# A change to a kernel

A Trainium2 kernel in raw Bass. Each change is traced through the code before it is run; then its result is given, and at the end why.

## The inputs

From the reference program:

~~~python
D_MODEL = 1024
BATCH = 1
SEQ = 256
DEPTH = 2
CONF_WIDTH = 512
CONF_KERNEL = 31
SSM_D_INNER = 1024
SSM_HEADDIM = 64
SSM_HEADS = SSM_D_INNER // SSM_HEADDIM
SSM_GROUPS = 2
SSM_STATE = 128
SSM_CONV = 4
SSM_CHUNK = 128
SSM_XBC = SSM_D_INNER + 2 * SSM_GROUPS * SSM_STATE
ATTN_HEADS = 8
ATTN_HEAD_DIM = 64
ATTN_WIDTH = ATTN_HEADS * ATTN_HEAD_DIM
MOBA_BLOCK = 256
MOBA_TOPK = 3
MOBA_Q_CHUNK = 64
FFN_DENSE = 2816
N_EXPERTS = 8
MOE_TOPK = 2
FFN_EXPERT = 3584
N_BRANCHES = 3
EPS = 1e-6
IN_SPLITS = (2 * CONF_WIDTH, SSM_D_INNER, SSM_XBC, SSM_HEADS, 3 * ATTN_WIDTH, N_BRANCHES * D_MODEL)
IN_WIDTH = 2 * CONF_WIDTH + SSM_D_INNER + SSM_XBC + SSM_HEADS + 3 * ATTN_WIDTH + N_BRANCHES * D_MODEL
kernel_name = 'hybrid_conformer_ssd_moba_moe_block'
~~~

The reference program's inputs, by name, type and shape:

~~~text
x: float32 [1, 256, 1024]
c: float32 [1, 1024]
norm1_w: float32 [2, 1024]
norm2_w: float32 [2, 1024]
ada_w: float32 [2, 1024, 6144]
ada_b: float32 [2, 6144]
w_in: float32 [2, 1024, 8208]
conf_conv_w: float32 [2, 31, 512]
conf_conv_b: float32 [2, 512]
conf_ln_w: float32 [2, 512]
conf_ln_b: float32 [2, 512]
conf_out: float32 [2, 512, 1024]
ssm_conv_w: float32 [2, 4, 1536]
ssm_conv_b: float32 [2, 1536]
ssm_dt_bias: float32 [2, 16]
ssm_A_log: float32 [2, 16]
ssm_D: float32 [2, 16]
ssm_norm_w: float32 [2, 1024]
ssm_out: float32 [2, 1024, 1024]
attn_out: float32 [2, 512, 1024]
mix_out: float32 [2, 1024, 1024]
ffn_w_gate: float32 [1, 1024, 2816]
ffn_w_up: float32 [1, 1024, 2816]
ffn_w_down: float32 [1, 2816, 1024]
moe_router_w: float32 [1, 1024, 8]
moe_router_b: float32 [1, 8]
moe_w_gate: float32 [1, 8, 1024, 3584]
moe_w_up: float32 [1, 8, 1024, 3584]
moe_w_down: float32 [1, 8, 3584, 1024]
final_norm_w: float32 [1024]
~~~

## The kernel

This version passes the check below. Parts that the changes do not touch are left out, as marked.

~~~python
import concourse.bass as bass
from concourse import mybir
from contextlib import ExitStack
P = 128
D_MODEL, SEQ, DEPTH = 1024, 256, 2
KT = D_MODEL // P
TT = SEQ // P
CONF_WIDTH, CONF_TAPS = 512, 31
CT = CONF_WIDTH // P
HEADS_S, GROUPS = 16, 2
DI = 1024
XT = 12
SSM_TAPS = 4
HEADS_A, DH = 8, 64
IN_WIDTH = 8208
DT_COL = 3584
FFN_DENSE, FFN_EXPERT, EXPERTS = 2816, 3584, 8
# ... lines 18 to 30 left out
HALF, QUARTER = 64, 32
# ... lines 32 to 51 left out
    plan, last, fills, nxt = {}, {}, [0] * SLOTS, 0
# ... lines 53 to 59 left out
        last[slot] = key
    return order, plan, last, fills
def expert_units():
# ... lines 63 to 68 left out
    return order, {key: n for n, key in enumerate(order)}
def trunk(nc, x_cols, c_cols, par_cols, final_rows, ada_units, dense_units, moe_units, out):
    fp32, i32 = mybir.dt.float32, mybir.dt.int32
    ALU, ACT, AX = mybir.AluOpType, mybir.ActivationFunctionType, mybir.AxisListType
# ... lines 73 to 76 left out
    with ctx:
        def sb(name, shape, dt=fp32):
            return ctx.enter_context(nc.sbuf_tensor(name, shape, dt))
        def sem(name):
            return ctx.enter_context(nc.semaphore(name))
# ... lines 82 to 97 left out
        ones = sb("ones", [P, P])
        triu = sb("triu", [P, P])
        striu = sb("striu", [P, P])
# ... lines 101 to 108 left out
        token_slot = sb("token_slot", [P, 2, TT])
        token_gate = sb("token_gate", [P, 2, TT])
# ... lines 111 to 120 left out
        cntf = sb("cntf", [1, EXPERTS + 2])
        cnt = sb("cnt", [1, EXPERTS + 2], i32)
        turn = sb("turn", [1, EXPERTS], i32)
        ps = ctx.enter_context(nc.psum_tensor("ps", [P, 8, 512], fp32))
# ... lines 125 to 145 left out
        xg = hT
        xg_all = proj[:, 16:36, :].rearrange("p a n -> p (a n)").rearrange("p (k n) -> p k n", k=KT)
# ... lines 148 to 150 left out
        h_tm = xg_all[:, :, 5 * P - 2 * P:].rearrange("p m (t n) -> p t m n", t=TT)
        p_early = proj[:, 38:40, :]
# ... lines 153 to 155 left out
        slots = proj[:, 42:44, :].rearrange("p a n -> p (a n)")
        slot_rows = proj[:, 46:48, :]
        gate_rows = cbm.rearrange("p g t n -> p (g t n)").rearrange("p (a n) -> p a n", a=2)
# ... lines 159 to 182 left out
        rt = cdec[:, :, :].rearrange("p a b -> p (a b)")[:, 0:20 * TT * EXPERTS].rearrange(
# ... lines 184 to 188 left out
        order_c = swap[:, 192:256].rearrange("p (a b) -> p a b", a=8)
# ... lines 190 to 248 left out
        zs_s = sem("z_silu")
        vt_s = sem("v_transposed")
        vtm_s = sem("v_tm_ready")
        sc_s = sem("scores_mm")
        msk_s = sem("scores_masked")
        mx_s = sem("scores_max")
        ex_s = sem("scores_exp")
        pr_s = sem("probs_ready")
        ptr_s = sem("probs_transposed")
        pte_s = sem("probs_T_ready")
        pv_s = sem("pv_mm")
        ao_s = sem("attn_ready")
        xst_s = sem("xs_transposed")
        xse_s = sem("xs_tm_ready")
        ac_s = sem("acum_mm")
        acs_s = sem("acum_ready")
        dcy_s = sem("decay_ready")
        cb_s = sem("cb_mm")
        cbm_s = sem("cb_masked")
        xd_s = sem("xdt_ready")
        stt_s = sem("state_mm")
        prev_s = sem("state_ready")
        bc_s = sem("acum_bcast_mm")
        seg_s = sem("seg_ready")
        ls_s = sem("lmat_exp")
        lm_s = sem("lmat_ready")
        y_s = sem("y_mm")
        yz_s = sem("y_gated")
        gsq_s = sem("group_squares")
        gst_s = sem("group_sums")
        gv_s = sem("group_var")
        gsd_s = sem("group_sd")
        gn_s = sem("group_normed")
        gate_s = sem("gates_sigmoid")
        om_s = sem("out_mm")
        mg_s = sem("merge_step")
        htr_s = sem("h_transposed")
        htm_s = sem("h_tm_ready")
        lg_s = sem("logits_mm")
        mk_s = sem("masks_ready")
# ... lines 289 to 294 stand in the diff
        pl_s = sem("late_gather_matrix")
        xg_s = sem("expert_tokens_ready")
        row_s = sem("token_rows_mm")
        rows_s = sem("token_rows_ready")
        gate1_s = sem("token_gates_ready")
        pk_s = sem("scatter_picks")
        pg_s = sem("scatter_matrix")
        c_s = sem("aux_bank_mm")
        cf_s = sem("aux_bank_free")
        gu_s = sem("gate_up_mm")
        sil_s = sem("silu_ready")
        hm_s = sem("h_mid_ready")
        dn_s = sem("down_mm")
        ye_s = sem("y_evacuated")
        fin_s = sem("final_rows_mm")
        mrow_s = sem("modulation_rows_mm")
        mrows_s = sem("modulation_rows_ready")
        ym_s = sem("last_y_modulated")
        fw_s = sem("final_weight_loaded")
        fsq_s = sem("final_squares")
        fvar_s = sem("final_var")
        fsd_s = sem("final_sd")
        o_s = sem("out_ready")
        od_s = sem("out_stored")
        vst = sem("vector_step")
        CV0 = 1
        HM0 = 2
        DN0 = 2
        CF0 = 2
        def released(key):
            kind, l, a = key
            if kind == "w":
                return proj_s, W_CHUNKS * l + a + 1
            if kind == "conf":
                return om_s, 16 * l + 2 * a + 2
            if kind == "attn":
                return om_s, 16 * l + 4 + 2 * a + 2
            if kind == "ssm":
                return om_s, 16 * l + 8 + a + 1
# ... lines 334 to 351 left out
        def y_bank(tile, t0, rows, c):
            if rows == P:
                return ps[:, 2 + 2 * tile + c, :], slice(512 * c, 512 * (c + 1))
            width, bank = 8 * rows, 4 if tile else 2 + t0 // HALF
            return ps[rows * c:rows * (c + 1), bank, 0:width], slice(width * c, width * (c + 1))
# ... lines 357 to 389 left out
        def expert_loop(eng, expert, finish=None):
# ... lines 391 to 404 left out
            places, to_form = {}, {}
            if finish is not None:
                with nc.body(tail, valid_engines=own):
                    passed = on(index, 1, EXPERTS)
                    def place(size):
                        if size != SIZES[0]:
                            places[size] = eng.mark_branch_hint_location()
                            return
                        with eng.If(passed > EXPERTS - 1):
                            places[None] = eng.mark_branch_hint_location()
# ... lines 415 to 425 left out
            for size, at in places.items():
# ... lines 427 to 447 left out
        def _(sp):
            for i, a in enumerate(ADA_ORDER):
# ... lines 450 to 452 left out
            for i, key in enumerate(ORDER):
# ... lines 454 to 490 left out
            sp.wait_ge(xg_s, KT * (EXPERTS + 1))
# ... lines 492 to 498 left out
        def _(pool):
# ... lines 500 to 504 left out
            g.memset(ones[:, :], 1.0).then_inc(pcst, 1)
# ... lines 506 to 508 left out
            g.affine_select(out=triu[:, :], in_=ones[:, :], compare_op=ALU.is_ge, fill=0.0, base=0,
                            pattern=[[1, P]], channel_multiplier=-1).then_inc(cst_s, 1)
            g.affine_select(out=striu[:, :], in_=ones[:, :], compare_op=ALU.is_gt, fill=0.0, base=0,
                            pattern=[[1, P]], channel_multiplier=-1).then_inc(cst_s, 1)
            for c0 in (0, 256):
                g.affine_select(out=amask[:, c0:c0 + P], in_=amask[:, c0:c0 + P], compare_op=ALU.is_ge, fill=NEG,
# ... lines 515 to 529 left out
            for n in range(ADA_FIRST, DEPTH * ADA_CHUNKS):
# ... lines 531 to 539 left out
                last = g.tensor_tensor(w, w, ccol[:, :].unsqueeze(2).broadcast_to([P, KT, 256]), ALU.mult)
                for half_k in (4, 2, 1):
# ... lines 542 to 544 left out
                    dst = w[:, 0:half_k, :] if half_k > 1 else aacc(n // ADA_CHUNKS, a).unsqueeze(1)
# ... lines 546 to 551 left out
        def _(pe):
# ... lines 553 to 563 left out
            def ada_column_sums(q):
                pe.wait_ge(aev_s, q + 1)
                for j in range(4):
                    col = 4 * (ADA_ORDER[2 * q] // 2) + j
                    last = mm(ps[:, 7 if col >= KT else 0, col:col + 1], asum[:, q % 2, j * P:(j + 1) * P], ones[:, 0:1],
                              start=True, stop=True)
                last.then_inc(asum_s, 1)
            def narrow_partials(w, width, ready=None):
                for k in range(KT):
                    c = k % 4
                    if ready:
                        ready(k)
# ... lines 576 to 585 left out
            def norm_sums(ni):
                for k in range(KT):
# ... lines 588 to 590 left out
                    last = mm(ps[:, 2, 0:SEQ], ones[:, :], sq[:, tile, :], start=(k == 0), stop=(k == KT - 1))
# ... lines 592 to 643 left out
            def pv(l, h):
# ... lines 645 to 647 left out
                c0, p0 = (h // 2) % 2 * SEQ, DH * (h % 2)
                mm(ps[p0:p0 + DH, 7, c0:c0 + SEQ], v_tm[:, 0, h * DH:(h + 1) * DH], pT[:, h % 2, 0:SEQ],
                   start=True, stop=False)
                mm(ps[p0:p0 + DH, 7, c0 + P:c0 + SEQ], v_tm[:, 1, h * DH:(h + 1) * DH], pT[:, h % 2, SEQ:384],
                   start=False, stop=True).then_inc(pv_s, 1)
            def acum_bcast(l, k):
# ... lines 654 to 656 left out
                for r in range(4):
                    h = 4 * hb + r
                    last = mm(ps[:, 3 + k % 2, r * P:(r + 1) * P], dts[:, 4, cc, h:h + 1].broadcast_to([P, P]),
                              triu[:, :], start=True, stop=True)
                last.then_inc(bc_s, 1)
            def y_batch(l, k):
# ... lines 663 to 666 left out
                for r in range(4):
                    h = 4 * hb + r
                    p0, c0 = DH * (h % 2), (r // 2) * SEQ + cc * P
                    dst = ps[p0:p0 + DH, 5 + hb % 2, c0:c0 + P]
# ... lines 671 to 692 left out
            def gate_up(g_slot, u_slot, j, x_src, n, first=False):
                for w, c0 in ((g_slot, 0), (u_slot, SEQ)):
                    if first and w == g_slot:
                        continue
                    for k in range(KT):
                        last = mm(ps[:, j, c0:c0 + n], wide(w)[:, k, j * P:(j + 1) * P], x_src[:, k, 0:n],
# ... lines 699 to 710 left out
            for l in range(DEPTH):
# ... lines 712 to 746 left out
                for k in range(CT):
                    last = mm(ps[:, 2, 0:SEQ], ones[:, :], cacc[:, k, :], start=(k == 0), stop=(k == CT - 1))
# ... lines 749 to 767 left out
                mm(ps[:, 2, 368:384], ones[:, :], dts[:, 4, 0, :], start=True, stop=True).then_inc(ac_s, 1)
# ... lines 769 to 771 left out
                for k in range(CT):
                    last = mm(ps[:, 2, 0:SEQ], ones[:, :], csq[:, k, :], start=(k == 0), stop=(k == CT - 1))
# ... lines 774 to 818 left out
                for idx in range(4):
# ... lines 820 to 826 left out
                    if idx == 2:
# ... lines 828 to 830 left out
                        for g in range(GROUPS):
                            for k in range(4):
                                last = mm(ps[:, 7, g * SEQ:(g + 1) * SEQ], ones[:, :], ysq[:, 4 * g + k, :],
# ... lines 834 to 851 left out
                if l == 0:
# ... lines 853 to 863 left out
                        if g:
                            dsl, dn = slot_of(("d", 0, g - 1))
                            pe.wait_ge(full[dsl], dn)
                            pe.wait_ge(hm_s, HM0 + 2 * g)
                            down(dsl, (g - 1) % 2, SEQ, g == 1, False)
                        if g:
                            ada_transpose(1, g - 1)
                    dsl, dn = slot_of(("d", 0, GD - 1))
                    pe.wait_ge(full[dsl], dn)
                    pe.wait_ge(hm_s, HM0 + 2 * GD)
                    down(dsl, (GD - 1) % 2, SEQ, False, True)
                    for q in range(GD - 1, ADA_CHUNKS // 2):
                        ada_transpose(1, q)
                    pe.wait_ge(ye_s, 1)
                    pe.wait_ge(ared_s, ADA_CHUNKS - ADA_FIRST // 2)
                    for m in range(KT):
                        pe.wait_ge(cf_s, m + 1)
                        for t in range(TT):
                            last = nc.tensor.transpose(ps[:, 6 + m % 2, t * P:(t + 1) * P],
                                                       ysb[:, t, m * P:(m + 1) * P], ident[:, :])
                        last.then_inc(c_s, 1)
            for m in range(KT):
                last = mm(ps[:, 4 + m // 4, (m % 4) * P:(m % 4 + 1) * P],
                          modc[:, 40 + m:41 + m].broadcast_to([P, P]), ident[:, :], start=True, stop=True)
            last.then_inc(mrow_s, 1)
            pe.wait_ge(mrows_s, 2)
            def turn(m):
                for t in range(TT):
                    last = nc.tensor.transpose(ps[:, 3 + 2 * t + m // 4, (m % 4) * P:(m % 4 + 1) * P],
                                               hT[:, m, t * P:(t + 1) * P], ident[:, :])
                    if m == KT - 1:
                        last.then_inc(htr_s, 1)
            def tile_ready(k):
                pe.wait_ge(h_s, 3 * KT + k + 1)
                if k:
                    turn(k - 1)
            narrow_partials(rw, EXPERTS, tile_ready)
            turn(KT - 1)
            narrow_sums(DEPTH, EXPERTS).then_inc(lg_s, 1)
# ... lines 903 to 936 stand in the diff
            def x_rows(t):
                for m in range(KT):
                    mm(out_bank(t, m // 4)[:, (m % 4) * P:(m % 4 + 1) * P], xT[:, m, t * P:(t + 1) * P], ident[:, :],
                       start=(m % 4 == 0), stop=False)
            def scatter(n, step, dst):
                for c in range(2):
                    m = step + 4 * c
                    if n == HALF:
                        r0 = HALF * c
                        mm(dst[c], ysb[r0:r0 + HALF, 0, step * P:(step + 1) * P], pgT[r0:r0 + HALF, 0, :],
                           start=True, stop=True).then_inc(c_s, 1)
                        continue
                    for st in range(n // P):
                        last = mm(dst[c], ysb[:, st, m * P:(m + 1) * P], pgT[:, st, :],
                                  start=(st == 0), stop=(st == n // P - 1))
                    last.then_inc(c_s, 1)
            FORM, TAIL = "form", "tail"
            def expert(n, e, before, finish=False):
                E0, S0, W0, L0 = e * UNITS, e * GE, e * (3 * GE), e * (4 * GE)
                def arrived(key):
                    u = AT[key]
                    pe.wait_ge(efull[u % EXP_SLOTS], e * (16 * (UNITS // EXP_SLOTS)) + 16 * (u // EXP_SLOTS + 1))
                    return u
                def token_step(step):
                    dst = [ps[:, 6 + c, 0:SEQ] for c in range(2)]
                    pe.wait_ge(cf_s, e * PER + CF0 + C1 + 2 * step)
                    with pe.If(e < 1):
                        pe.wait_ge(pl_s, TT)
                        for c in range(2):
                            for t in range(TT):
                                last = mm(dst[c], h_tm[:, t, step + 4 * c, :], p_late[:, t, :],
                                          start=(t == 0), stop=(t == TT - 1))
                            last.then_inc(c_s, 1)
                    with pe.Else():
                        pe.wait_ge(pg_s, e * 2)
                        pe.wait_ge(ye_s, e + 1)
                        by_rows(pe, before, lambda rows: scatter(rows, step, dst))
                        pe.nop()
                def x_rows_early():
                    with pe.If(e > EXPERTS - 2):
                        pe.wait_ge(cf_s, CF0 + C1 + PER * EXPERTS)
                        x_rows(0)
                def tokens_ready(kind, g, h):
                    if kind == "g" and g == 0:
                        pe.wait_ge(xg_s, e * KT + 4 * (h + 1))
                def rows_stationary(n):
                    blocks, width = token_blocks(n), 4 * n
                    def product(kind, g, bank):
                        for t0, rows in blocks:
                            for h in range(2):
# ... lines 987 to 989 left out
                                for k in range(4):
                                    for c in range(P // rows):
                                        last = mm(ps[rows * c:rows * (c + 1), bank, 4 * t0:4 * (t0 + rows)],
                                                  xg[:, 4 * h + k, t0:t0 + rows],
# ... lines 994 to 1054 left out
                def quarter_rows(n):
                    def product(kind, g, bank):
                        for h in range(2):
                            tokens_ready(kind, g, h)
                            w = cols4(arrived((kind, g, h)))
                            for k in range(4):
                                for c in range(2):
                                    r0 = n * (2 * (k % 2) + c)
                                    last = mm(ps[r0:r0 + n, bank, 0:SEQ], xg[:, 4 * h + k, 0:n],
# ... lines 1064 to 1074 left out
                    def sum_and_turn(g):
                        pe.wait_ge(esil_s, S0 + g + 1)
                        pe.wait_ge(ehm_s, S0 + g + 1)
                        for part, c0 in ((silx, 0), (hst, P)):
                            for j in range(2):
                                last = mm(ps[:, 4 + g % 2, c0 + 2 * j * n:c0 + 2 * (j + 1) * n],
# ... lines 1081 to 1115 left out
                def weights_stationary(n):
                    def tile(g, j):
                        if g or j > 1:
                            pe.wait_ge(whm_s, L0 + 4 * g + j - 1)
                        for kind, c0 in (("g", 0), ("u", SEQ)):
                            for h in range(2):
# ... lines 1122 to 1124 left out
                                for k in range(4):
                                    last = mm(ps[:, j % 2, c0:c0 + n], w[:, k, j * P:(j + 1) * P], xg[:, 4 * h + k, 0:n],
# ... lines 1127 to 1131 left out
                    def down_wide(g, part_of=None):
                        pe.wait_ge(whm_s, L0 + 4 * g + 4)
                        for h in range(2):
# ... lines 1135 to 1137 left out
                            for t, (t0, rows) in enumerate(token_blocks(n)):
# ... lines 1139 to 1192 left out
        def _(act):
            a_ = nc.scalar.activation
            def norm_squares(ni):
                for i in range(KT // 2):
# ... lines 1197 to 1200 left out
                    elif ni == 2:
                        act.wait_ge(cf_s, CF0 + 2 * i + 2)
                    else:
                        act.wait_ge(cf_s, CF0 + 2 * KT + KT * EXPERTS + 2 * i + 2)
# ... lines 1205 to 1211 left out
            def ada_evac(q):
# ... lines 1213 to 1215 left out
                a_(asum[:, q % 2, :], ps[:, 3 + q, :], ACT.Copy).then_inc(aev_s, 1)
# ... lines 1217 to 1219 left out
            def norm(ni):
# ... lines 1221 to 1224 left out
                if ni == 2 * DEPTH - 1:
                    act.wait_ge(mrow_s, 1)
                    for hf in range(2):
                        a_(mod_rows[:, hf * 512:(hf + 1) * 512], ps[:, 4 + hf, :], ACT.Copy).then_inc(mrows_s, 1)
# ... lines 1229 to 1237 left out
            def evac(l, n):
                act.wait_ge(proj_s, W_CHUNKS * l + n + 1)
                a_(proj[:, 2 * n:2 * n + 2, :], ps[:, n % 2, :].rearrange("p (a b) -> p a b", a=2),
                   ACT.Copy).then_inc(ev_s, 1)
            def evac_y(n):
                for t0, rows in token_blocks(n):
                    for c in range(max(2, P // rows)):
                        src, cols = y_bank(t0 // P, t0 % P, rows, c)
                        last = a_(ysb[t0 % P:t0 % P + rows, t0 // P, cols], src, ACT.Copy)
                last.then_inc(ye_s, 1)
            for l in range(DEPTH):
# ... lines 1249 to 1272 left out
                for q in range(4):
                    act.wait_ge(xst_s, 5 * l + q + 1)
                    a_(xs_tm[:, q // 2, (q % 2) * 512:(q % 2 + 1) * 512], ps[:, 3 + q, :],
                       ACT.Copy).then_inc(xse_s, 1)
                act.wait_ge(xst_s, 5 * l + 5)
                a_(b_tm[:, :, :], ps[:, 7, 0:SEQ].rearrange("p (a b) -> p a b", a=2), ACT.Copy).then_inc(xse_s, 1)
# ... lines 1279 to 1293 left out
                for i in range(12):
# ... lines 1295 to 1300 left out
                               accum_out=smx[:, b, 2, 1:2]).then_inc(ex_s, 1)
                    if i >= 5:
                        lmat_exp(i - 5)
                    evac(l, 20 + i)
                    if i == 0:
                        for t in range(TT):
                            act.wait_ge(vt_s, 2 * l + t + 1)
                            a_(v_tm[:, t, :], ps[:, 5 + t, :], ACT.Copy).then_inc(vtm_s, 1)
                    if 1 <= i <= 4:
                        for h in (2 * i - 2, 2 * i - 1):
                            act.wait_ge(ptr_s, HEADS_A * l + h + 1)
                            a_(pT[:, h % 2, :], ps[:, 5 + h % 2, 0:384], ACT.Copy).then_inc(pte_s, 1)
                    if i == 4:
                        for g in range(GROUPS):
                            act.wait_ge(stt_s, 2 * l + g + 1)
                            a_(prev[:, g, :], ps[:, 5 + g, :], ACT.Copy).then_inc(prev_s, 1)
                lmat_exp(7)
                act.wait_ge(ev_s, 2 + W_CHUNKS * (l + 1))
                for g in range(3):
                    a_(proj[:, GATE + 8 * g:GATE + 8 * g + 8, :], proj[:, GATE + 8 * g:GATE + 8 * g + 8, :],
                       ACT.Sigmoid).then_inc(gate_s, 1)
                for g in range(GROUPS):
                    act.wait_ge(yz_s, 4 * l + 2 * g + 2)
                    a_(ysq[:, 4 * g:4 * g + 4, :], proj[:, Z + 4 * g:Z + 4 * g + 4, :], ACT.Square).then_inc(gsq_s, 1)
                act.wait_ge(gv_s, l + 1)
                a_(gr[:, 1, :, :], gr[:, 0, :, :], ACT.Sqrt).then_inc(gsd_s, 1)
                norm(2 * l + 1)
                shift(2 * l + 1, acolw[:, 1, :], modc[:, 24:32])
                if l == 0:
                    for T in range(2 * GD):
                        act.wait_ge(gu_s, T + 1)
                        a_(sil[:, T % 2, :], ps[:, T % 2, 0:SEQ], ACT.Silu).then_inc(sil_s, 1)
                    act.wait_ge(dn_s, DN0 + GD)
                    evac_y(SEQ)
            for t in range(TT):
                act.wait_ge(htr_s, t + 1)
                for hf in range(2):
                    last = a_(h_tm[:, t, 4 * hf:4 * hf + 4, :], ps[:, 3 + 2 * t + hf, :].rearrange("p (m n) -> p m n", m=4),
                              ACT.Copy)
# ... lines 1340 to 1351 stand in the diff
                def rows_silu(g, width):
                    act.wait_ge(unit_s, E0 + AT["g", g, 1] + 1)
                    if g >= 2:
                        act.wait_ge(ehm_s, S0 + g - 1)
                    a_(silx[:, g % 2, 0:width], ps[:, 0, 0:width], ACT.Silu).then_inc(esil_s, 1)
                def rows_h_T(g, width):
                    act.wait_ge(eht_s, S0 + g + 1)
                    if g >= 2:
                        act.wait_ge(unit_s, E0 + AT["d", g - 2, 1] + 1)
                    a_(hmt[:, g % 2, 0:width], ps[:, 4 + g % 2, 0:width], ACT.Copy).then_inc(ehte_s, 1)
                def part_copy(g):
                    act.wait_ge(unit_s, E0 + AT["g", g, 1] + 1)
                    if g >= 2:
                        act.wait_ge(eht_s, S0 + g - 1)
                    a_(silx[:, g % 2, 0:SEQ], ps[:, 0, 0:SEQ], ACT.Copy).then_inc(esil_s, 1)
                def quarter_silu(g):
                    act.wait_ge(eht_s, S0 + g + 1)
                    a_(hmt[:, g % 2, 512:512 + P], ps[:, 4 + g % 2, 0:P], ACT.Silu).then_inc(qsil_s, 1)
                if n == QUARTER:
                    part_copy(0)
                    for g in range(1, GE):
                        part_copy(g)
                        quarter_silu(g - 1)
                        if g == 1:
                            after = count_after(act, e)
                    quarter_silu(GE - 1)
                    act.sem_inc(wsil_s, 4 * GE)
                elif n <= P:
                    width = 4 * n
                    rows_silu(0, width)
                    for g in range(1, GE):
                        rows_silu(g, width)
                        rows_h_T(g - 1, width)
                        if g == 1:
                            after = count_after(act, e)
                    rows_h_T(GE - 1, width)
                    act.sem_inc(wsil_s, 4 * GE)
                    act.sem_inc(qsil_s, GE)
                else:
# ... lines 1391 to 1405 left out
                if n <= HALF:
                    a_(ysb[:, 0, 0:512], ps[:, 2, :], ACT.Copy).then_inc(ye_s, 1)
# ... lines 1408 to 1427 left out
        def _(dve):
            v = nc.vector
            steps = [0]
            def then_wait(ins):
                steps[0] += 1
                ins.then_inc(vst, 1)
                dve.wait_ge(vst, steps[0])
            for s, n in ((ev_s, 2), (cv_s, CV0), (hm_s, HM0), (dn_s, DN0), (cf_s, CF0)):
                dve.sem_inc(s, n)
            v.memset(ssq[:, :, :], 1.0)
            then_wait(v.memset(cntf[:, :], 0.0))
# ... lines 1439 to 1446 left out
            for i, turned in enumerate((stk[:, :], stk2[:, :], ident[:, :])):
                width = turned.shape[-1]
                then_wait(v.tensor_tensor(xc[:, 8, 0:width], turned, slot_f[:, 0:width], ALU.mult))
                then_wait(v.tensor_reduce(row_of[:, i:i + 1], xc[:, 8, 0:width], AX.X, ALU.add))
            v.tensor_scalar(row_of[:, 3:4], row_of[:, 2:3], float(P), None, ALU.add)
            def bc(ap, n):
                return ap.unsqueeze(1).broadcast_to([P, n, ap.shape[-1]])
            def ada_reduce(l, q, dst):
                dve.wait_ge(atr_s, (ADA_CHUNKS * l + 2 * q - ADA_FIRST) // 2 + 1)
                v.tensor_reduce(dst[:, 4 * q:4 * q + 4],
                                ps[:, ada_bank(l, q), :].rearrange("p (a b) -> p a b", a=4),
                                AX.X, ALU.add).then_inc(ared_s, 1)
            def modulation_bias(l, q0, q1, src):
                dve.wait_ge(ared_s, (ADA_CHUNKS * l + 2 * q1 - ADA_FIRST) // 2)
                c0, c1 = 4 * q0, 4 * q1
                then_wait(v.tensor_tensor(modc[:, c0:c1], src[:, c0:c1], pcol[:, l, R_ADA + c0:R_ADA + c1], ALU.add))
            def first_columns(q1, c0, bank):
                dve.wait_ge(asum_s, q1)
                return v.tensor_tensor(modc[:, c0:c0 + KT], ps[:, bank, c0:c0 + KT],
                                       pcol[:, 0, R_ADA + c0:R_ADA + c0 + KT], ALU.add)
# ... lines 1467 to 1487 left out
            def head_scores(l, h):
# ... lines 1489 to 1495 left out
                v.reduce_max(smx[:, b, 0, 0:1], sc[:, b, 0:P], AX.X)
                then_wait(v.reduce_max(smx[:, b, 0, 1:2], sc[:, b, P:384], AX.X))
# ... lines 1498 to 1536 left out
            for l in range(DEPTH):
# ... lines 1538 to 1600 left out
                for t in range(TT):
                    last = v.tensor_tensor(xdt[:, t, :].rearrange("p (h d) -> p h d", d=DH),
                                           xs_tm[:, t, :].rearrange("p (h d) -> p h d", d=DH),
                                           dts[:, 3, t, :].unsqueeze(2).broadcast_to([P, HEADS_S, DH]), ALU.mult)
                then_wait(last)
                dve.wait_ge(dcy_s, l + 1)
                v.tensor_tensor(xdtd.rearrange("p (h d) -> p h d", d=DH),
                                xdt[:, 0, :].rearrange("p (h d) -> p h d", d=DH),
                                dec[:, 1, :].unsqueeze(2).broadcast_to([P, HEADS_S, DH]), ALU.mult).then_inc(xd_s, 1)
# ... lines 1610 to 1663 left out
                    last = residual(l, idx, 16)
                    last.then_inc(mg_s, 1)
                dve.wait_ge(mg_s, 16 * (l + 1))
                rms(2 * l + 1)
                if l == 0:
                    for T in range(2 * GD):
                        g = T // 2
                        dve.wait_ge(sil_s, T + 1)
                        dve.wait_ge(dn_s, g + 1)
                        v.tensor_tensor(hm[:, g % 2, T % 2, :], sil[:, T % 2, :], ps[:, T % 2, SEQ:2 * SEQ],
                                        ALU.mult).then_inc(hm_s, 1)
                        if T % 2 == 0 and T > 2:
                            ada_reduce(1, T // 2 - 2, modn)
                    for q in range(GD - 2, ADA_CHUNKS // 2):
                        ada_reduce(1, q, modn)
                    for m in range(KT):
                        dve.wait_ge(c_s, m + 1)
                        v.scalar_tensor_tensor(xT[:, m, :], ps[:, 6 + m % 2, 0:SEQ], modc[:, 40 + m:41 + m], xT[:, m, :],
                                               ALU.mult, ALU.add).then_inc(cf_s, 1)
                    dve.wait_ge(cf_s, CF0 + KT)
                    modulation_bias(1, 0, ADA_CHUNKS // 2, modn)
            R = [rt[:, i, :, :] for i in range(20)]
            narrow_copy(DEPTH)
            v.tensor_copy(slots[:, 0:SEQ], slot_f[:, :])
            v.tensor_scalar(slots[:, SEQ:2 * SEQ], slot_f[:, :], float(SEQ), None, ALU.add)
            dve.wait_ge(lg_s, 1)
            then_wait(v.tensor_tensor(R[0], ps[:, 2, 0:16].rearrange("p (a b) -> p a b", a=2), bc(rb[:, :], TT), ALU.add))
            then_wait(v.tensor_scalar(R[1], bc(slot_f[:, 0:EXPERTS], TT), -1.0, float(EXPERTS), ALU.mult, ALU.add))
            logits = R[0]
            for pick, (m_, mask_) in enumerate(((2, 10), (3, 11))):
                then_wait(v.tensor_reduce(rt[:, m_, :, 0:1], logits, AX.X, ALU.max))
                then_wait(v.tensor_tensor(R[4], logits, rt[:, m_, :, 0:1].broadcast_to([P, TT, EXPERTS]), ALU.is_equal))
                then_wait(v.tensor_tensor(R[5], R[4], R[1], ALU.mult))
                then_wait(v.tensor_reduce(rt[:, 6, :, 0:1], R[5], AX.X, ALU.max))
                v.tensor_tensor(R[16 + pick], rt[:, 6, :, 0:1].broadcast_to([P, TT, EXPERTS]), R[1], ALU.is_gt)
                then_wait(v.tensor_tensor(R[mask_], R[1], rt[:, 6, :, 0:1].broadcast_to([P, TT, EXPERTS]), ALU.is_equal))
                if pick == 0:
                    then_wait(v.scalar_tensor_tensor(R[7], R[10], NEG, logits, ALU.mult, ALU.add))
                    logits = R[7]
# ... lines 1703 to 1722 stand in the diff
            rank, place = order_c[:, 2, 0:OTHERS], order_c[:, 3, 0:OTHERS]
            def gates():
                dve.wait_ge(rx_s, 1)
                then_wait(v.tensor_scalar(rt[:, 8, :, 2:3], rt[:, 8, :, 1:2], 1.0, None, ALU.add))
                then_wait(v.reciprocal(token_gate[:, 0, :], rt[:, 8, :, 2]))
                v.tensor_tensor(token_gate[:, 1, :], rt[:, 8, :, 1], token_gate[:, 0, :], ALU.mult).then_inc(gate1_s, 1)
            def ranks():
                then_wait(v.scalar_tensor_tensor(order_c[:, 1, :], order_c[:, 0, :], float(EXPERTS), slot_f[:, 0:EXPERTS],
                                                 ALU.mult, ALU.subtract))
                then_wait(v.tensor_tensor(order_m, weight.unsqueeze(1).broadcast_to(square),
                                          weight.unsqueeze(2).broadcast_to(square), ALU.is_gt))
                then_wait(v.tensor_reduce(rank, order_m, AX.X, ALU.add))
            def places():
                then_wait(v.tensor_scalar(place, rank, -2.0, 2.0 * OTHERS - 1.0, ALU.mult, ALU.add))
                then_wait(v.scalar_tensor_tensor(place, rank, 2.0, place, ALU.mult, ALU.min))
                then_wait(v.tensor_tensor(order_m, slot_f[:, 0:OTHERS].unsqueeze(2).broadcast_to(square),
                                          place.unsqueeze(1).broadcast_to(square), ALU.is_equal))
            def placed(values, dst):
                then_wait(v.tensor_tensor(order_t[:, 0, :, :], order_m, values.unsqueeze(1).broadcast_to(square), ALU.mult))
                then_wait(v.tensor_reduce(dst, order_t[:, 0, :, :], AX.X, ALU.add))
            def counts():
                v.tensor_copy(order_c[:, 4, 0:1], order_c[:, 0, 0:1])
                placed(order_c[:, 0, 1:EXPERTS], order_c[:, 4, 1:EXPERTS])
                dve.wait_ge(rk_s, 1)
                v.tensor_copy(cnt[0:1, 2:EXPERTS + 1], order_c[0:1, 4, 1:EXPERTS])
            def turns():
                placed(slot_f[:, 1:EXPERTS], order_c[:, 5, 1:EXPERTS])
                then_wait(v.memset(order_c[:, 5, 0:1], 0.0))
                v.tensor_copy(turn[:, :], order_c[0:1, 5, :]).then_inc(ord_s, 1)
            def first_slots():
                v.tensor_copy(order_c[:, 6, 0:1], order_c[:, 7, 0:1])
                placed(order_c[:, 7, 1:EXPERTS], order_c[:, 6, 1:EXPERTS])
                v.tensor_copy(first_slot[:, 0:EXPERTS], order_c[0:1, 6, :])
                v.tensor_copy(first_slot[:, EXPERTS:], cntf[0:1, EXPERTS + 1:])
            def rows():
                table = [P, 4, EXPERTS]
                here = row_of[:, :].unsqueeze(2).broadcast_to(table)
                v.tensor_tensor(order_t[:, 0:1, :, :].rearrange("p t a b -> p (t a b)")[:, 0:4 * EXPERTS].rearrange(
                    "p (a b) -> p a b", a=4), order_c[:, 4, :].unsqueeze(1).broadcast_to(table), here, ALU.is_gt)
                then_wait(v.scalar_tensor_tensor(slot_of_row[:, :, :], order_c[:, 6, :].unsqueeze(1).broadcast_to(table),
                                                 1.0, here, ALU.add, ALU.add))
                then_wait(v.tensor_tensor(slot_of_row[:, :, :], slot_of_row[:, :, :], order_t[:, 0:1, :, :].rearrange(
                    "p t a b -> p (t a b)")[:, 0:4 * EXPERTS].rearrange("p (a b) -> p a b", a=4), ALU.mult))
                then_wait(v.tensor_scalar(slot_of_row[:, :, :], slot_of_row[:, :, :], -1.0, None, ALU.add))
            def late_gather():
                for t in range(TT):
                    last = v.tensor_scalar(p_late[:, t, :], slots[:, SEQ:2 * SEQ], token_slot[:, 0, t:t + 1], None,
                                           ALU.is_equal)
                then_wait(last)
# ... lines 1772 to 1783 stand in the diff
            def merge(step, products):
                for c in range(2):
                    m = step + 4 * c
                    dve.wait_ge(c_s, products + 2 * step + c + 1)
                    v.scalar_tensor_tensor(xT[:, m, :], ps[:, 6 + c, 0:SEQ], modc[:, 40 + m:41 + m],
                                           xT[:, m, :], ALU.mult, ALU.add).then_inc(cf_s, 1)
            def expert(n, e, before):
                def token_step(step):
                    with dve.If(e < 1):
                        for c in range(2):
                            dve.wait_ge(c_s, e * PER + C1 + 2 * step + c + 1)
                            v.tensor_copy(xg_all[:, step + 4 * c, SEQ:2 * SEQ], ps[:, 6 + c, 0:SEQ]).then_inc(cf_s, 1)
                    with dve.Else():
                        merge(step, e * PER + C1)
                def next_tokens(after):
                    def tokens(width):
                        first = dve.value_load(first_slot[0:1, ds(e + 1, 1)], min_val=0, max_val=5 * P - width)
                        v.tensor_copy(xg[:, :, 0:width], xg_all[:, :, ds(first, width)]).then_inc(xg_s, KT)
                    by_rows(dve, after, tokens)
                def matrix():
                    kind = {QUARTER: 0, HALF: 1}.get(n, 2)
                    tiles = (n + P - 1) // P
                    for st in range(tiles):
                        v.scalar_tensor_tensor(picks, slot_rows, slot_of_row[:, kind + st, ds(e, 1)], gate_rows,
                                               ALU.is_equal, ALU.mult).then_inc(pk_s, 1)
                        dve.wait_ge(pk_s, 2 * e + st + 1)
                        v.tensor_tensor(pgT[:, st, :], picks[:, 0, :], picks[:, 1, :], ALU.add).then_inc(pg_s, 1)
                        dve.wait_ge(pg_s, 2 * e + st + 1)
                    if tiles == 1:
                        dve.sem_inc(pk_s, 1)
                        dve.sem_inc(pg_s, 1)
                E0, S0, L0 = e * UNITS, e * GE, e * (4 * GE)
                def rows_hidden(n):
                    width = 4 * n
                    for g in range(GE):
                        dve.wait_ge(esil_s, S0 + g + 1)
                        dve.wait_ge(unit_s, E0 + AT["u", g, 1] + 1)
                        if g >= 2:
                            dve.wait_ge(eht_s, S0 + g - 1)
# ... lines 1823 to 1936 left out
def parameter_columns(np, t):
    def rows(v):
        return np.broadcast_to(v, (P,) + v.shape)
# ... lines 1940 to 1954 left out
def kernel(**inputs):
# ... lines 1956 to 1961 left out
    t = {"x_cols": inputs["x"][0].T.reshape(KT, P, SEQ).transpose(1, 0, 2).reshape(P, KT * SEQ),
         "c_cols": columns(inputs["c"][0]), "par_cols": parameter_columns(np, inputs),
         "final_rows": np.broadcast_to(inputs["final_norm_w"], (P, D_MODEL))}
# ... lines 1965 to 1978 left out
~~~

## The check

Each version is built for the chip and then run in the instruction-level simulator with its race detector on. The run must end, and the outputs must be finite and agree with the reference within bounds. A version can fail by a data race, a semaphore race, a deadlock, NaN or inf, wrong values, a read of memory that it has not written, or a refusal by the build. The simulator fills memory that was never written with NaN and refuses most reads of bytes that still belong to an earlier tile. The race detector takes semaphore waits and drains, with what follows from them, as order. Queue order serves between TensorE's matmuls and transposes, except in the row-tile case below; on another engine it does not order a compute instruction's write after an earlier compute instruction's read, whatever the distance. It also counts as data races, when nothing orders them, two engines on one PSUM bank and 32-partition quadrant, reads included; two matmuls from different row tiles of one tiling mode into one bank and quadrant; and two Pool instructions in which different Q7 cores both read or both write the same 16 partitions, the cores being counted from each operand's start partition. A wait on an engine's compute instruction covers its earlier compute instructions. Most reads of SBUF or PSUM bytes last written under another tensor's name are refused, padding included.

## Change 1, to the kernel above

~~~diff
--- before.py
+++ after.py
@@ -289,6 +289,8 @@
         re_s = sem("router_exp_in")
         rx_s = sem("router_exp")
         cum_s = sem("slots_mm")
+        ecount_s = sem("expert_counts_mm")
+        tslot_s = sem("token_slots_ready")
         rk_s = sem("slots_ready")
         ord_s = sem("expert_order_ready")
         p_s = sem("gather_matrix")
@@ -903,34 +905,35 @@
             pe.wait_ge(mk_s, 1)
             mask = rt[:, 12, :, :]
             below = rt[:, 13, :, :]
-            def token_sums(c0, terms):
+            def token_sums(bank, c0, terms):
                 for i, (weights, values) in enumerate(terms):
-                    last = mm(ps[:, 1, c0:c0 + EXPERTS], weights[:, :], values, start=(i == 0), stop=(i == len(terms) - 1))
+                    last = mm(ps[:, bank, c0:c0 + EXPERTS], weights[:, :], values, start=(i == 0), stop=(i == len(terms) - 1))
                 return last
             lower = [(ones, below[:, t, :]) for t in range(TT)]
-            token_sums(0, lower + [(striu, mask[:, 0, :])])
-            token_sums(8, lower + [(ones, mask[:, 0, :]), (striu, mask[:, 1, :])])
-            token_sums(16, lower)
-            token_sums(24, [(ones, mask[:, t, :]) for t in range(TT)]).then_inc(cum_s, 1)
+            token_sums(0, 24, [(ones, mask[:, t, :]) for t in range(TT)])
+            token_sums(0, 16, lower).then_inc(ecount_s, 1)
+            token_sums(1, 0, lower + [(striu, mask[:, 0, :])])
+            token_sums(1, 8, lower + [(ones, mask[:, 0, :]), (striu, mask[:, 1, :])]).then_inc(cum_s, 1)
             C1, PER = 2 * KT, KT
             pe.wait_ge(htm_s, TT)
-            for m in range(KT):
-                if m >= 2:
-                    pe.wait_ge(cf_s, CF0 + KT + m - 1)
-                for t in range(TT):
-                    pe.wait_ge(p_s, t + 1)
-                    last = mm(ps[:, 6 + m % 2, 0:SEQ], h_tm[:, t, m, :], p_early[:, t, :],
-                              start=(t == 0), stop=(t == TT - 1))
-                last.then_inc(c_s, 1)
-            for values, bank in ((token_slot, 3), (token_gate, 2)):
-                if bank == 2:
-                    pe.wait_ge(gate1_s, 1)
+            for values, bank, ready in ((token_gate, 2, gate1_s), (token_slot, 3, tslot_s)):
+                pe.wait_ge(ready, 1)
                 for pick in range(2):
                     for t in range(TT):
                         c0 = (TT * pick + t) * P
                         last = mm(ps[:, bank, c0:c0 + P], values[:, pick, t:t + 1].broadcast_to([P, P]), ident[:, :],
                                   start=True, stop=True)
                 last.then_inc(row_s, 1)
+            for m in range(KT):
+                if m >= 4:
+                    pe.wait_ge(cf_s, CF0 + KT + m - 3)
+                    pe.wait_ge(xg_s, m - 3)
+                for t in range(TT):
+                    pe.wait_ge(p_s, t + 1)
+                    last = mm(ps[:, 4 + m % 4, 0:SEQ], h_tm[:, t, m, :], p_early[:, t, :],
+                              start=(t == 0), stop=(t == TT - 1))
+                last.then_inc(c_s, 1)
+            pe.wait_ge(cf_s, CF0 + 2 * KT)
             pe.wait_ge(rk_s, 1)
             def out_bank(t, hf):
                 return ps[:, 6 + hf if t == 0 else hf, :]
@@ -1340,12 +1343,12 @@
                 last.then_inc(htm_s, 1)
             act.wait_ge(re_s, 1)
             a_(rt[:, 8, :, 1:2], rt[:, 8, :, 0:1], ACT.Exp).then_inc(rx_s, 1)
-            for m in range(KT):
-                act.wait_ge(cf_s, CF0 + KT + m + 1)
-                a_(xg[:, m, :], xg_all[:, m, 0:SEQ], ACT.Copy).then_inc(xg_s, 1)
-            for i, (rows, bank) in enumerate(((slot_rows, 3), (gate_rows, 2))):
+            for i, (rows, bank) in enumerate(((gate_rows, 2), (slot_rows, 3))):
                 act.wait_ge(row_s, i + 1)
                 a_(rows, ps[:, bank, :].rearrange("p (a b) -> p a b", a=2), ACT.Copy).then_inc(rows_s, 1)
+            for m in range(KT):
+                act.wait_ge(c_s, KT + m + 1)
+                a_(xg[:, m, :], ps[:, 4 + m % 4, 0:SEQ], ACT.Copy).then_inc(xg_s, 1)
             act.wait_ge(rk_s, 1)
             def expert(n, e, before):
                 E0, S0, W0, L0 = e * UNITS, e * GE, e * (3 * GE), e * (4 * GE)
@@ -1703,20 +1706,10 @@
             v.tensor_tensor(R[13], R[16], R[17], ALU.add)
             v.tensor_tensor(R[12], R[10], R[11], ALU.add).then_inc(mk_s, 1)
             v.tensor_tensor(rt[:, 8, :, 0:1], rt[:, 3, :, 0:1], rt[:, 2, :, 0:1], ALU.subtract).then_inc(re_s, 1)
-            dve.wait_ge(cum_s, 1)
-            then_wait(v.tensor_tensor(rt[:, 18:20, :, :], rt[:, 10:12, :, :],
-                                      ps[:, 1, 0:16].rearrange("p (a b) -> p a b", a=TT).unsqueeze(1).broadcast_to(
-                                          [P, 2, TT, EXPERTS]), ALU.mult))
-            then_wait(v.tensor_reduce(token_slot[:, :, :], rt[:, 18:20, :, :], AX.X, ALU.add))
-            for t in range(TT):
-                last = v.tensor_scalar(p_early[:, t, :], slots[:, 0:SEQ], token_slot[:, 0, t:t + 1], None, ALU.is_equal)
-            then_wait(last)
-            for t in range(TT):
-                v.scalar_tensor_tensor(p_early[:, t, :], slots[:, 0:SEQ], token_slot[:, 1, t:t + 1], p_early[:, t, :],
-                                       ALU.is_equal, ALU.add).then_inc(p_s, 1)
-            v.tensor_copy(order_c[:, 0, :], ps[:, 1, 24:32])
-            v.tensor_copy(order_c[:, 7, :], ps[:, 1, 16:24])
-            then_wait(v.tensor_copy(cntf[0:1, 1:2], ps[0:1, 1, 24:25]))
+            dve.wait_ge(ecount_s, 1)
+            v.tensor_copy(order_c[:, 0, :], ps[:, 0, 24:32])
+            v.tensor_copy(order_c[:, 7, :], ps[:, 0, 16:24])
+            then_wait(v.tensor_copy(cntf[0:1, 1:2], ps[0:1, 0, 24:25]))
             v.tensor_copy(cnt[:, :], cntf[:, :]).then_inc(rk_s, 1)
             weight = order_c[:, 1, 1:EXPERTS]
             square = [P, OTHERS, OTHERS]
@@ -1772,12 +1765,29 @@
                 for t in range(TT):
                     v.scalar_tensor_tensor(p_late[:, t, :], slots[:, SEQ:2 * SEQ], token_slot[:, 1, t:t + 1],
                                            p_late[:, t, :], ALU.is_equal, ALU.add).then_inc(pl_s, 1)
-            steps_between = (gates, ranks, places, counts, turns, first_slots, rows)
+            gates()
+            ranks()
+            places()
+            dve.wait_ge(cum_s, 1)
+            then_wait(v.tensor_tensor(rt[:, 18:20, :, :], rt[:, 10:12, :, :],
+                                      ps[:, 1, 0:16].rearrange("p (a b) -> p a b", a=TT).unsqueeze(1).broadcast_to(
+                                          [P, 2, TT, EXPERTS]), ALU.mult))
+            then_wait(v.tensor_reduce(token_slot[:, :, :], rt[:, 18:20, :, :], AX.X, ALU.add))
+            for t in range(TT):
+                last = v.tensor_scalar(p_early[:, t, :], slots[:, 0:SEQ], token_slot[:, 0, t:t + 1], None, ALU.is_equal)
+                if t == 0:
+                    last.then_inc(tslot_s, 1)
+            then_wait(last)
+            for t in range(TT):
+                v.scalar_tensor_tensor(p_early[:, t, :], slots[:, 0:SEQ], token_slot[:, 1, t:t + 1], p_early[:, t, :],
+                                       ALU.is_equal, ALU.add).then_inc(p_s, 1)
+            counts()
+            turns()
             for m in range(KT):
                 dve.wait_ge(c_s, KT + m + 1)
-                v.tensor_copy(xg_all[:, m, 0:SEQ], ps[:, 6 + m % 2, 0:SEQ]).then_inc(cf_s, 1)
-                if m < KT - 1:
-                    steps_between[m]()
+                v.tensor_copy(xg_all[:, m, 0:SEQ], ps[:, 4 + m % 4, 0:SEQ]).then_inc(cf_s, 1)
+            first_slots()
+            rows()
             late_gather()
             dve.wait_ge(ord_s, 1)
             C1, PER = 2 * KT, KT
~~~

### Trace

1. The diff, in order.
- Two new semaphores, `ecount_s` and `tslot_s`.
- PE: `token_sums` takes a bank. Count sums go to bank 0 columns 24:32 and 16:24 (`ecount_s`), slot sums to bank 1 columns 0:16 (`cum_s`).
- PE: row products move ahead of the gather, gates into bank 2 (`gate1_s`), slots into bank 3 (`tslot_s`). The gather rotates over banks 4 to 7, with waits on `cf_s` and `xg_s` from m=4, then `cf_s` at CF0+2*KT.
- ACT: rows are evacuated first. `xg` is now copied from PSUM behind `c_s` instead of from `xg_all` behind `cf_s`.
- DVE: counts are read from bank 0. `gates`, `ranks`, `places` run before the `cum_s` wait, then token slots, `p_early`, `counts`, `turns`, eight PSUM copies, `first_slots`, `rows`.

2. Is bank 0 free when the count sums write it? PE waits `mk_s` at 1, which DVE posts after reading the logits. Those logits depend on layer 1's second norm, which follows layer 1's evacuations and merges. The printed dense-FFN readers of banks 0 and 1 belong to layer 0, long before. The second group's `start=True` at 16:24 clears the written bits of the bank, but the 24:32 group is already finished and its data stays. DVE waits `ecount_s` at 1, and TensorE matmuls complete in program order per the Trainium skill's TensorE page, so both groups have landed. While DVE reads bank 0, PE writes bank 1. No conflict there.

3. When is bank 0 or 1 written again by PE? `out_bank` for t=1 names banks 0 and 1, and the experts use banks 0 and 1. `rk_s` is now posted before DVE reads bank 1. Does that expose the read of `ps[:, 1, 0:16]`? The new `pe.wait_ge(cf_s, CF0 + 2 * KT)` = 18 is met only by DVE's eighth gather copy, which comes after that read on the same engine, and a wait covers earlier instructions. Closed by that line.

4. Row products. Gates: `token_gate[:, 0]` is waited through `vst`, and `token_gate[:, 1]` carries `gate1_s`. Slots: `tslot_s` rides on the t=0 `p_early` instruction, issued after `then_wait` on the `token_slot` reduce. `then_wait(last)` takes the t=1 instruction, so each gets one increment. Bank 2 held the logits, read before `mk_s`. Bank 3 held transposes that ACT read before `htm_s` reached 2, which PE waits for. ACT then reads gates on `row_s` at 1 (bank 2) while PE writes bank 3, and slots on `row_s` at 2 while PE goes to banks 4 onward. The order of `rows`, banks and values agrees: gate first, slot second.

5. DVE moved steps. `ranks` reads `order_c[:, 0, :]`, whose copy precedes a `then_wait` on the `cntf` copy. `places` and `placed` wait on their chains. `p_early` second pass reads the first pass after `then_wait(last)`. `counts` reads `order_m` formed in `places`. `first_slots` needs `order_c[:, 7, :]`, copied early, and `rows` needs rows 4 and 6, both waited. Whether `order_m` or `order_t` overlays `rt` rows still needed before `cum_s` is decided by lines left out; the verdict does not use it.

6. Does a cycle exist? `gates` waits `rx_s`, which ACT posts after `re_s`, itself posted by DVE earlier. PE needs `gate1_s`, then `tslot_s`; the latter needs `cum_s`, already posted by PE before these waits. ACT needs `row_s` 1 and 2, then `c_s`. No cycle.

7. Gather loop on PE. m=0..3 write banks 4, 5, 6, 7 with no slot wait. Banks 4, 5 and 6 were released by `htm_s`. m=4 writes bank 4 after `cf_s` >= 2+8+1 = 11 (DVE copy of m=0) and `xg_s` >= 1 (ACT copy of m=0). m=7 writes bank 7 after `cf_s` >= 14 and `xg_s` >= 4. So PE against each reader is ordered.

8. Are the two readers of one gather bank ordered against each other? ACT has:
`act.wait_ge(c_s, KT + m + 1)`
`a_(xg[:, m, :], ps[:, 4 + m % 4, 0:SEQ], ACT.Copy).then_inc(xg_s, 1)`
DVE has:
`dve.wait_ge(c_s, KT + m + 1)`
`v.tensor_copy(xg_all[:, m, 0:SEQ], ps[:, 4 + m % 4, 0:SEQ]).then_inc(cf_s, 1)`
For m=0 both wait `c_s` >= 9 and both read bank 4, columns 0:256, all four quadrants. For m=3 both wait 12 and read bank 7. For m=7 both wait 16 and read bank 7 again.

9. Is there some other edge? Before the change ACT waited `cf_s` at CF0+KT+m+1 and read SBUF `xg_all`, so PSUM had a single reader; that wait is removed. In the new ACT loop no wait names a semaphore that DVE posts for its gather copies. DVE's loop waits only `c_s`, never `xg_s`. The `cf_s` and `xg_s` waits on PE at m=4 join both copies of m=0 before the product of m=4, but do not order those two copies with each other. At m=4 both are again released by the same `c_s` >= 13. Before the loop, DVE's `counts` and `turns` contain no wait on ACT's copy. The pair stays unordered at every m.

10. Does a read beside a read matter? The Trainium skill's PSUM page says a ScalarE read and a VectorE read of one bank and 32-partition quadrant at once raise the collision error and can return wrong data, reads included. The check counts such unordered pairs as data races.

11. Remaining places. `xg` overlays `hT`; PE's transposes from it precede `c_s`, so ACT's write is ordered. The totals of `xg_s` and `cf_s` in this phase remain eight each, so later thresholds hold. Both new operands are legal: ScalarE and VectorE may read fp32 PSUM.

12. Weighing: the release logic around banks 0 to 3 and the slot rotation hold. The paired ACT and DVE reads of banks 4 to 7 have no edge between them on any schedule, first at m=0. No earlier deadlock or build refusal appears in the printed lines. The forecast is a PSUM bank conflict reported as a data race.

Verdict before the run: it fails with a data race (chance of passing: 3 in 100).

### Result

The version failed with a data race.

~~~text
PsumBankConflict: PSUM bank conflict (core 0): Activation READ(ps) and the earlier DVE READ(ps) both use PSUM bank 4, partitions 0-31, and nothing orders them: the earlier instruction is DVE instruction #853 and engine Activation is only synchronized with DVE instructions through #844.
Prior Instruction I-11969 : DVE TensorCopy wait:S[aux_bank_mm]>=9 out=[dt.float32@proj_set+4096:[[16384, 128], [1, 256]]] in=[dt.float32@ps_set+2048:[[4096, 128], [1, 256]]]  update:S[aux_bank_free]++1
Current Instruction I-9836 : ACT Activation wait:S[aux_bank_mm]>=9 out=[dt.float32@hT_set:[[2048, 128], [1, 256]]] in=[dt.float32@ps_set+2048:[[4096, 128], [1, 256]], 0, 1, 0] func=ActivationFunctionType.Copy  update:S[expert_tokens_ready]++1
~~~

## Trying a fix

Steps 8 to 10 of the trace found this fault: DVE #853 and the Activation are the m=0 copies of bank 4, both released by `aux_bank_mm` at 9. Activation knows DVE only through #844, so its copy must wait for DVE's `cf_s` post.

~~~diff
--- before.py
+++ after.py
@@ -1348,5 +1348,5 @@
                 a_(rows, ps[:, bank, :].rearrange("p (a b) -> p a b", a=2), ACT.Copy).then_inc(rows_s, 1)
             for m in range(KT):
-                act.wait_ge(c_s, KT + m + 1)
+                act.wait_ge(cf_s, CF0 + KT + m + 1)
                 a_(xg[:, m, :], ps[:, 4 + m % 4, 0:SEQ], ACT.Copy).then_inc(xg_s, 1)
             act.wait_ge(rk_s, 1)
~~~

`cf_s` at 11 + m is posted by DVE's copy of the same m, so each ACT read follows the DVE read. The next DVE read of that bank follows PE's product at m + 4, which waits for `xg_s` at m + 1. No cycle arises, since DVE's copy never needs ACT's copy of the same m. The remaining risk is a second fault behind this one, likely where `order_m` or `order_t` overlays `rt` in lines left out. Chance of passing: 83 in 100.

The patched version passed the check.

The pass confirms that ordering ACT's copy after DVE's by `cf_s` closes the conflict; the patched version was not run on a chip. This cures the fault and keeps the PSUM source, but gives up the overlap of the two copies of one product. DVE waiting for `xg_s` at `m + 1` would be the mirrored place. The forecast's overlay of `order_m` or `order_t` was a guess at left-out lines, and no fault showed there. The argument from PE's product at `m + 4` holds only for m = 0 to 3. For m = 4 to 7 the gather loop has no such product, and what orders ACT's reads before the next use of banks 4 to 7 rests partly on left-out lines; for these only the pass speaks.

## Why change 1 failed

The deciding rule is in the Trainium skill's PSUM page: overlapping ScalarE and VectorE reads of one bank and quadrant are a hardware error, with mostly wrong read data. A chip would be harmed whenever the two reads overlap; this kernel was not run on one. Before the change ACT read `xg_all` in SBUF, behind DVE's copy, so DVE was the sole reader of the gather banks.

The trace in hindsight. The forecast was right, and for the real cause. Steps 8 and 9 decided it, and step 10 supplied the rule that reads count.

Step 3 rests the closing of the bank 1 read on the `cf_s` wait at 18 alone. That wait is enough but not needed for it: PE's earlier waits on `tslot_s` and `p_s` already come after DVE's read.

Two places stayed thin. Step 5 left the overlay of `order_m` to unprinted lines. Step 7 named `htm_s` as releasing banks 4, 5 and 6 but gave nothing for the first write of bank 7. The patched version keeps the same step order and bank rotation, so its pass settles both for the simulator only.

To carry over. When a copy is redirected from an SBUF tile to the PSUM bank behind it, list every engine that still reads that bank. Accesses by two different engines to the same bank and 32-partition quadrant need an edge between them, even if both only read; a matmul count that releases both does not give that edge.
